# A change to a kernel

A Trainium2 kernel in raw Bass. Each change is traced through the code before it is run; then its result is given, and at the end why.

## The inputs

From the reference program:

~~~python
D_MODEL = 2048
BATCH = 1
SEQ = 256
DEPTH = 1
N_META = 16
GRID_W = 64
C_HY = 1024
HY_ORDER = 2
HY_EMB = 33
HY_HID = 64
SHORT_K = 3
C_FN = 1024
FN_GROUPS = 4
C_NA = 1024
NA_HEADS = 16
NA_HEAD_DIM = C_NA // NA_HEADS
NA_KH_MAX = 8
NA_KW = 16
NA_QB = 16
NA_KU = 32
N_BRANCH = 3
EPS = 1e-6
NEG_INF = -1e30
SPLIT_SIZES = ((HY_ORDER + 1) * C_HY, C_HY, C_FN, C_FN, 3 * C_NA, C_NA, N_BRANCH * D_MODEL)
N_IN = sum(SPLIT_SIZES)
kernel_name = 'hybrid_hyena_fnet_natten_encoder'
_drawn_inputs = setup_inputs
def setup_inputs(seed: int = 0) -> dict:
    key = jax.random.key(seed)
    ks = jax.random.split(key, 24)
    def nrm(k, shape, std):
        return std * jax.random.normal(k, shape, jnp.float32)
    L = SEQ + N_META
    decay0 = jnp.linspace(math.log(1e-2) / 1.5, math.log(1e-2) / 0.3, C_HY, dtype=jnp.float32)
    return {
        'x': nrm(ks[0], (BATCH, SEQ, D_MODEL), 1.0),
        'meta_tokens': nrm(ks[1], (N_META, D_MODEL), 1.0),
        'norm_g': 1.0 + nrm(ks[2], (DEPTH, D_MODEL), 0.02),
        'w_in': nrm(ks[3], (DEPTH, D_MODEL, N_IN), D_MODEL ** -0.5),
        'hy_conv_w': nrm(ks[4], (DEPTH, SHORT_K, (HY_ORDER + 1) * C_HY), SHORT_K ** -0.5),
        'hy_conv_b': nrm(ks[5], (DEPTH, (HY_ORDER + 1) * C_HY), 0.02),
        'hy_flt_w1': nrm(ks[6], (DEPTH, HY_EMB, HY_HID), HY_EMB ** -0.5),
        'hy_flt_b1': nrm(ks[7], (DEPTH, HY_HID), 0.1),
        'hy_flt_w2': nrm(ks[8], (DEPTH, HY_HID, HY_HID), HY_HID ** -0.5),
        'hy_flt_b2': nrm(ks[9], (DEPTH, HY_HID), 0.1),
        'hy_flt_w3': nrm(ks[10], (DEPTH, HY_HID, HY_HID), HY_HID ** -0.5),
        'hy_flt_b3': nrm(ks[11], (DEPTH, HY_HID), 0.1),
        'hy_flt_w4': nrm(ks[12], (DEPTH, HY_HID, HY_ORDER * 2 * C_HY), 0.5 * L ** -0.5),
        'hy_flt_freq': 1.0 + nrm(ks[13], (DEPTH, HY_HID), 0.1),
        'hy_decay': jnp.broadcast_to(decay0, (DEPTH, HY_ORDER, 2, C_HY)) + nrm(ks[14], (DEPTH, HY_ORDER, 2, C_HY), 0.1),
        'hy_skip': nrm(ks[15], (DEPTH, HY_ORDER, C_HY), 0.5),
        'na_rpb': nrm(ks[16], (DEPTH, NA_HEADS, 2 * NA_KH_MAX - 1, 2 * NA_KW - 1), 0.1),
        'na_meta_bias': nrm(ks[17], (DEPTH, NA_HEADS, N_META), 0.1),
        'w_branch_a': nrm(ks[18], (DEPTH, C_HY, D_MODEL), C_HY ** -0.5),
        'w_branch_b': nrm(ks[19], (DEPTH, C_FN, D_MODEL), C_FN ** -0.5),
        'w_branch_c': nrm(ks[20], (DEPTH, C_NA, D_MODEL), C_NA ** -0.5),
        'w_out': nrm(ks[21], (DEPTH, D_MODEL, D_MODEL), D_MODEL ** -0.5),
        'final_g': 1.0 + nrm(ks[22], (D_MODEL,), 0.02),
    }
def setup_inputs(seed=0):
    import zlib
    import numpy as np
    out = dict(_drawn_inputs(seed))
    spreads = {}
    factors = {'norm_g': 4.802,
     'hy_conv_b': 3.776,
     'na_rpb': 50.936,
     'na_meta_bias': 173.157,
     'final_g': 22.656}
    for name, (base, spread) in spreads.items():
        noise = np.random.default_rng([zlib.crc32(name.encode()), seed]).standard_normal(out[name].shape)
        drawn = base * np.exp(spread * noise) if base else spread * noise
        out[name] = jnp.asarray(drawn.astype(out[name].dtype))
    for name, factor in factors.items():
        out[name] = (out[name] * factor).astype(out[name].dtype)
    return out
~~~

## The kernel

This version passes the check below. Parts that the changes do not touch are left out, as marked.

~~~python
from contextlib import ExitStack
import math
import numpy as np
import concourse.bass as bass
from concourse import mybir
F32 = mybir.dt.float32
F32R = mybir.dt.float32r
ALU = mybir.AluOpType
ACT = mybir.ActivationFunctionType
D = 2048
L = 272
NM = 16
NG = L - NM
C = 1024
CC = 256
CH = C // CC
KT = D // 128
EPS = 1e-6
GRID_W = 64
KW = 16
HEADS = 16
HC = HEADS // CH
RPB_R, RPB_C = 15, 31
HID, EMB = 64, 33
# ... lines 25 to 33 left out
WB = 2 * CC
JW = D // WB
S2 = 18
W3 = W2 + JW * S2
NW = W3 + 4 * JW
# ... lines 39 to 49 left out
LAST = CH - 1
def slab_of(c, t):
    return EARLY + c * S1 + t
def bank_of(c, b):
    return 2 * (b % 2) if c >= 0 else 2 * (b == 9)
def halves_of(c, b):
    return 2 * (slab_of(c, 2 * b + 1) + 1) if c >= 0 else 2 * (4 if b == 9 else 2)
def blocks_read(c, name):
    before = 2 + c * NBLK + BLOCK_AT[name] + 1
    return before - 1 if c == LAST and name == "ngate" else before
# ... lines 60 to 99 left out
    te, to, tr = slice(NM, NM + 128), slice(NM + 128, L), slice(0, NM)
# ... lines 101 to 138 left out
def build(nc, x, meta, w_stream, filt_in, sym_in, fch_in, ftok_in, net_in, negt_in, mask_in, ident_in, params_in, w4,
# ... lines 140 to 151 left out
    stat = place("stat", [128, 16])
# ... lines 153 to 188 left out
    pT_lo = place("pT_lo", [128, 2, NG], F32R)
# ... lines 190 to 233 left out
    xin = place("xin", [128, 3, D])
    at[0] = attn_at
    net = place("net", [128, 3 * HID + 4 + L])
    mlpw, zt = net[:, 0:3 * HID + 4], net[0:EMB, 3 * HID + 4:]
# ... lines 238 to 256 left out
    h = place("h", [128, 2, D])
    fg = place("fg", [128, D])
    at[0] = m_end
    hg = place("hg", [128, 2, D])
    fsq = place("fsq", [128, 2, JW])
    fjunk = place("fjunk", [128, 2, D])
    CW, CB, SK, NGC = 0, 72, 96, 112
    with ExitStack() as ctx:
        ps = ctx.enter_context(nc.psum_tensor("ps", [128, 8, 512], F32))
        def sem(name):
            return ctx.enter_context(nc.semaphore(name))
        w_landed = [sem(f"w_landed{i}") for i in range(4)]
        hi_done = sem("hi_done")
        lo_done = sem("lo_done")
        half_used = sem("half_used")
        out_mm = sem("out_mm")
        mt_mm = sem("mt_mm")
        x_landed = [sem(f"x_landed{i}") for i in range(3)]
# ... lines 275 to 280 stand in the diff
        ident_landed = sem("ident_landed")
        small_landed = sem("small_landed")
        table_landed = {n: sem(f"{n}_landed") for n in ("filt", "sym", "fch", "ftok")}
        mask_landed = sem("mask_landed")
        w4_landed = sem("w4_landed")
        dec_landed = sem("dec_landed")
        hid_hi = sem("hid_hi")
        hid_done = sem("hid_done")
        w4hi_done = sem("w4hi_done")
        w4lo_done = sem("w4lo_done")
        mlp_mm = sem("mlp_mm")
        mlp_red = sem("mlp_red")
        mlp_sin = sem("mlp_sin")
        x_sq = sem("x_sq")
# ... lines 295 to 365 left out
        f_sq = sem("f_sq")
        f_var = sem("f_var")
        f_std = sem("f_std")
        f_rstd = sem("f_rstd")
        f_done = sem("f_done")
        f1_done = sem("f1_done")
        out_written = sem("out_written")
        pool_link = sem("pool_link")
        zeroed = sem("zeroed")
        dve_link = sem("dve_link")
        block = ctx.enter_context(nc.Block())
        SMALL = 10
        @block.sync
# ... lines 379 to 388 stand in the diff
                sp.dma_start(raw[:, w, :], w_stream[w]).then_inc(w_landed[w], 16)
            for w in range(4, NW):
                sp.wait_ge(half_used, 2 * (w - 3))
                sp.dma_start(raw[:, w % 4, :], w_stream[w]).then_inc(w_landed[w % 4], 16)
            sp.wait_ge(f_done, 1)
            sp.dma_start(out[0:128, :], hg[:, 0, :]).then_inc(out_written, 16)
            sp.wait_ge(f_done, 2)
            sp.dma_start(out[128:256, 0:D // 2], hg[:, 1, 0:D // 2]).then_inc(out_written, 16)
# ... lines 397 to 402 stand in the diff
            pool.dma_start(params[:, :], params_in).then_inc(small_landed, 16)
            pool.dma_start(negt[:, :], negt_in).then_inc(small_landed, 16)
            pool.dma_start(mask[:, :], mask_in).then_inc(mask_landed, 16)
            def load_filter(g):
                if g:
                    pool.wait_ge(h4_mm, 3 * g)
                    pool.wait_ge(env_done, 3 * g)
                for rows in (slice(0, HID), slice(HID, 2 * HID)):
                    pool.dma_start(w4s[rows, :, :].rearrange("p d n -> p (d n)"), w4[g]).then_inc(w4_landed, 16)
                pool.dma_start(absd[:, :, :].rearrange("p d n -> p (d n)"),
                               decay[g].partition_broadcast(128)).then_inc(dec_landed, 16)
            for stacked in (sd_rest[0:STACK, :, :].rearrange("p d n -> p (d n)"), uT_hi[0:STACK, 2, :],
# ... lines 415 to 428 left out
            def load_bias_rows(c):
                for s in range(2):
                    src = bass.AP(rpb.tensor, c * (HC * RPB_R * RPB_C) + ((5 - s) * RPB_C + KW - GRID_W),
                                  [[1, GRID_W], [RPB_R * RPB_C, HC], [1, RPB_W]])
                    pool.dma_start(rows_t[64 * s:64 * s + 64, :, :], src).then_inc(b_landed, 16)
                pool.dma_start(meta_t[:, :], mbias[bass.ds(c, 1), :].rearrange("a n -> (a n)").partition_broadcast(128)
                               ).then_inc(b_landed, 16)
            def make_bias(c):
                pool.wait_ge(b_landed, (c + 1) * 48)
                for hh in range(HC):
# ... lines 439 to 441 left out
                    msk = mask[:, :].rearrange("p (a k) -> p a k", a=1).broadcast_to([128, 6, GRID_W])
                    nc.gpsimd.tensor_tensor(grid, toeplitz, msk, ALU.add)
# ... lines 444 to 459 left out
            for c in range(LAST):
# ... lines 461 to 474 left out
            store_y(LAST, 0, ya_done)
            pool.wait_ge(inv_mm, 2 * CH)
            load_y(1, 16 * (3 * CH - 1))
            store_y(LAST, 2, yc_done)
# ... lines 479 to 483 left out
        def pair_of():
            order = [kind for j in range(JW) for kind in
                     [("gate", j, 0)] + [("turn", j - 1)] * (j > 0) + [("branch", j, 0)] +
                     [(what, j, b) for b in (1, 2) for what in ("gate", "branch")]]
            order += [("out", 0), ("turn", JW - 1)] + [("out", i) for i in range(1, JW)]
# ... lines 489 to 491 left out
        def _(pe):
            mm = nc.tensor.matmul
            def three(out_ap, a_hi, a_lo, b_hi, b_lo, first, last, skip=False):
                mm(out_ap, a_hi, b_hi, start=first, stop=False)
                mm(out_ap, a_hi, b_lo, start=False, stop=False)
                return mm(out_ap, a_lo, b_hi, start=False, stop=last)
            def stacked(out_ap, a, b, first, last):
                return mm(out_ap, a, b, start=first, stop=last)
            def mlp_matmul(layer):
                if layer == 0:
                    pe.wait_ge(first_landed, 32)
                else:
                    pe.wait_ge(mlp_sin, layer)
                for part in range(2):
                    rows = slice(HID * part, HID * part + HID)
                    if layer == 0:
                        ins = mm(ps[rows, 3, 0:HL], mlpw[0:EMB, 0:HID], zt[:, HL * part:HL * part + HL], start=True, stop=True)
                    else:
                        ins = mm(ps[rows, 3, 0:HL], mlpw[rows, HID * layer:HID * layer + HID], hid[rows, :], start=True, stop=True)
# ... lines 511 to 520 left out
            def make_h4(g, tt):
# ... lines 522 to 534 left out
                mm(out_ap, hid_s[:, p:p + n], w4_hi[:, :, :].rearrange("p d n -> p (d n)"), start=True, stop=False)
                mm(out_ap, hid_s[:, p:p + n], w4_lo[:, :, :].rearrange("p d n -> p (d n)"), start=False,
# ... lines 537 to 553 left out
            def filter_f(g):
                bank = 7
                pe.wait_ge(kx_evac, g + 1)
                for ri in range(2):
                    out_ap, wide_ap = (ps[0:n, bank, CC * ri:CC * ri + CC] for n in (NM, 3 * NM))
                    col, step = 512 + NM * ri, 4 * NM
                    mm(wide_ap, filt_hi[:, col:col + 3 * NM], sd_hi[:, 0, ri, :], start=True, stop=False)
                    mm(out_ap, filt_hi[:, col:col + NM], sd_lo[:, 0, ri, :], start=False, stop=False)
                    stacked(out_ap, filt_hi[0:STACK, FSTACK + col:FSTACK + col + NM], sd_rest[0:STACK, ri, :], False, False)
                    col += step
                    mm(out_ap, filt_hi[:, col:col + NM], sd_lo[:, 1, ri, :], start=False, stop=False)
                    last = mm(wide_ap, filt_hi[:, col:col + 3 * NM], sd_hi[:, 1, ri, :], start=False, stop=True)
# ... lines 566 to 595 left out
            def turn(src, bank):
                for t, (p, n) in enumerate(TOK):
                    for i in range(2):
                        dst = ps[:, bank, CC * t + 128 * i:CC * t + 128 * i + 128] if t < 2 else \
                            ps[0:n, bank + 1, 128 * i:128 * i + 128]
                        last = nc.tensor.transpose(dst, src[:, i, p:p + n], ident[:, :])
# ... lines 602 to 611 left out
            def forward_extra():
                for ri in range(2):
                    out_ap, wide_ap = (ps[0:n, 4, CC * ri:CC * ri + CC] for n in (NM, 3 * NM))
                    col, rest = 9 * L + NM * ri, 9 * L + 4 * NM + 3 * NM * ri
                    mm(wide_ap, sym_hi[:, col:col + 3 * NM], uT_hi[:, ri, :], start=True, stop=False)
                    mm(out_ap, sym_hi[:, col:col + NM], uT_lo[:, ri, :], start=False, stop=False)
                    last = stacked(wide_ap, sym_hi[0:STACK, rest:rest + 3 * NM], uT_hi[0:STACK, 2, :], False, True)
                last.then_inc(fwd_mm, 1)
            def wide_half(bank, ri, chans):
                for f in range(2):
                    back = 2 * L + 2 * L * f + L * ri
                    mm(ps[:, bank, 0:L], y_hi[:, f, ri, chans], sym_hi[:, back:back + L], start=f == 0, stop=False)
                    mm(ps[:, bank, 0:HL], y_lo[:, f, ri, chans], sym_hi[:, back:back + HL], start=False, stop=False)
# ... lines 625 to 642 left out
            def scores(hh):
                for a in range(2):
                    ks = slice(NM, NM + L) if a == 0 else slice(0, L)
                    q_both = q_two[:, hh, 128 * a:128 * a + 128]
                    mm(ps[:, 6 + a, 0:L], q_both, k_hi[:, hh, ks], start=True, stop=False)
                    last = mm(ps[:, 6 + a, 0:L], q_both, k_lo[:, hh, ks], start=False, stop=True)
# ... lines 649 to 658 left out
            def attend(hh):
                out_ap = ps[:, 7, NG:2 * NG]
                first, second = (v_two[:, HC * t + hh, :] for t in range(2))
                mm(out_ap, first, pT_hi[:, 0, :], start=True, stop=False)
                mm(out_ap, first, pT_lo[:, 0, :], start=False, stop=False)
                mm(ps[0:64, 7, NG:2 * NG], vT_rest[0:STACK, 64 * hh:64 * hh + 64], pT_rest[0:STACK, :], start=False, stop=False)
                mm(out_ap, second, pT_hi[:, 1, :], start=False, stop=False)
                mm(out_ap, second, pT_lo[:, 1, :], start=False, stop=True).then_inc(pv_mm, 1)
# ... lines 667 to 682 left out
                last.then_inc(n2_mm, 1)
            def wide_slab(w, pair, a_hi, a_lo, k0, count, p0):
                for kh in range(2):
                    pe.wait_ge(lo_done, 2 * w + kh + 1)
                    for tt in range(2):
                        toks = slice(p0 + 128 * tt, p0 + 128 * tt + 128)
                        for kk in range(2):
                            k = k0 + 2 * kh + kk
                            cols = slice(WB * kk, WB * kk + WB)
                            last = three(ps[:, pair + tt, :], a_hi[:, k, toks], a_lo[:, k, toks], w_hi[:, w % 2, kh, cols],
                                         w_lo[:, w % 4, kh, cols], k == 0, k == count - 1)
                        if tt == 0 and w >= W3 and k == count - 1:
# ... lines 695 to 700 stand in the diff
            pe.wait_ge(x_scaled, 1)
            pe.wait_ge(x1_scaled, 1)
            turn_x(range(4))
            first_slabs()
            proj_half(2, 2, 0, NM, 0)
            pe.wait_ge(mlp_red, 3)
            proj_half(2, 2, 0, NM, 1)
            pe.wait_ge(hid_done, 1)
            make_h4(0, 0)
            make_h4(0, 1)
            proj_half(3, 2, 1, NM, 0)
            make_h4(0, 2)
# ... lines 713 to 717 left out
            for c in range(CH):
                for t in range(S1):
                    name, _, n = BLOCKS[t // 2]
                    if t % 2 == 0:
                        pe.wait_ge(proj_read, 1 + c * NBLK + t // 2 - (c == LAST and name == "fgate"))
                    if c == LAST and name in ("fin", "fgate"):
# ... lines 724 to 808 left out
                    if c < LAST:
# ... lines 810 to 855 left out
            for j in range(JW):
# ... lines 857 to 884 left out
            for i in range(JW):
                pair = pair_free(("out", i))
                for q in range(4 if i < JW - 1 else 2):
# ... lines 888 to 890 left out
                    if i == 0 and q == 1:
                        turn_merged(JW - 1)
            last_slabs(pair)
        @block.scalar
        def _(act):
# ... lines 896 to 904 left out
            def square(t):
                n = TOK[t][1]
                act.wait_ge(x_landed[t], 16)
                if t < 2:
                    act.wait_ge(x_sq, t + 1)
                A(ps[0:n, 4:8, :].rearrange("p a n -> p (a n)"), xin[0:n, t, :], ACT.Square,
                  accum_out=stat[0:n, t:t + 1]).then_inc(x_sq, 1)
            def deviation(t, squares_):
                n = TOK[t][1]
                act.wait_ge(x_sq, squares_)
                A(stat[0:n, 8 + t:9 + t], stat[0:n, t:t + 1], ACT.Sqrt, scale=1.0 / D, bias=stat[0:n, 11:12]).then_inc(x_std, 1)
# ... lines 916 to 918 left out
            def turned_high(ks):
                for k in ks:
                    act.wait_ge(xt_mm, k + 1)
                    A(xn_hi[:, k, :], ps[:, 4 + k % 4, 0:L], ACT.Copy, scale=params[:, NGC + k:NGC + k + 1]).then_inc(xt_hi, 1)
            act.wait_ge(eps_set, 1)
            A(stat[:, 15:16], stat[:, 11:12], ACT.Sqrt)
# ... lines 925 to 958 left out
            for part in range(2):
                ins = A(hid_s[0:HID, HL * part:HL * part + HL], hid[HID * part:HID * part + HID, :], ACT.Copy)
            ins.then_inc(hid_hi, 1)
            act.wait_ge(zeroed, 1)
            def envelope(g, tt):
# ... lines 964 to 966 left out
                A(envel[0:n, m % 2, :, :], absd[0:n, :, :], ACT.Exp, scale=negt[0:n, tt:tt + 1]).then_inc(env_done, 1)
# ... lines 968 to 1024 left out
            def evac(c, name, b):
                bank = bank_of(c, b)
                act.wait_ge(half_used, halves_of(c, b))
                src = ps[:, bank:bank + 2, 0:L]
                src16 = ps[:, bank:bank + 2, 0:NG]
                if name in ("u", "x1", "x2"):
# ... lines 1031 to 1033 left out
                    for i in range(2):
                        ins = A(dst[:, i, p0:L], ps[:, bank + i, 0:L - p0], ACT.Identity,
                                bias=params[:, bass.ds(c * 2 + (CB + t0 + i), 1)],
                                scale=params[:, bass.ds(c * 2 + (CW + 24 + t0 + i), 1)])
                elif name == "q":
                    for hh in range(HC):
                        r = slice(64 * (hh % 2), 64 * (hh % 2) + 64)
                        ins = A(q_two[r, hh, :].rearrange("p (r n) -> p r n", r=4),
                                ps[r, bank + hh // 2, 0:NG].rearrange("p (r n) -> p r n", r=4)[:, :, ::-1], ACT.Copy, scale=0.125)
# ... lines 1043 to 1054 left out
                else:
# ... lines 1056 to 1060 left out
                    ins = A(gate[:, :, :], src16, ACT.Tanh, scale=0.5)
# ... lines 1062 to 1072 left out
            def attended(c, hh):
                r = slice(64 * (hh % 2), 64 * (hh % 2) + 64)
                low = slice(64 - 64 * (hh % 2), 128 - 64 * (hh % 2))
                act.wait_ge(pv_mm, c * HC + hh + 1)
                if hh < HC - 1:
                    act.wait_ge(pt_mm, c * HC + hh + 2)
                if c and hh < 2:
                    act.wait_ge(yc_done, c)
                A(o[r, hh // 2, :].rearrange("p (r n) -> p r n", r=4),
                  ps[low, 7, NG:2 * NG].rearrange("p (r n) -> p r n", r=4)[:, :, ::-1], ACT.Copy).then_inc(o_half, 1)
            def spectra(c, fs, order):
                for f in fs:
# ... lines 1085 to 1088 left out
                    if f == 2 and order == 1:
                        attended(c, 2)
# ... lines 1091 to 1096 left out
            def soft(c, hh):
                act.wait_ge(smax_done, c * HC + hh + 1)
                for a in range(2):
                    ins = A(sco[:, a, :], sco[:, a, :], ACT.Exp, bias=stat[:, 2 + a:3 + a], accum_out=stat[:, 4 + a:5 + a])
# ... lines 1101 to 1139 left out
            for c in range(0, CH):
                for t in range(S1):
# ... lines 1142 to 1144 left out
                    if t == 15:
                        attended(c, 3)
                        if c < LAST:
# ... lines 1148 to 1152 left out
                    if t % 2 and t not in (7, 15) and (c < LAST or t != 19):
# ... lines 1154 to 1161 left out
                    if t in (10, 12):
                        attended(c, (t - 10) // 2)
# ... lines 1164 to 1175 left out
                    if t in (16, 17) and c < LAST:
                        channels_high(c + 1, t == 17)
                    if c == LAST and t == 18:
                        split_branch(0)
                    if c == LAST and t == 19:
# ... lines 1181 to 1186 left out
            for j in range(JW):
# ... lines 1188 to 1195 left out
            def squares(i, tt):
                act.wait_ge(h_sum, 2 * i + tt + 1)
                A(fjunk[:, tt, WB * i:WB * i + WB], h[:, tt, WB * i:WB * i + WB], ACT.Square,
                  accum_out=fsq[:, tt, i:i + 1]).then_inc(f_sq, 1)
            A(stat[:, 12:13], ident[:, 0:1], ACT.Sqrt)
            for i in range(JW):
                for t in range(4):
                    if i == 0 and t == 1:
                        merged_high(JW - 1)
                    if W3 + 4 * i + t + 2 < NW:
                        split_both(W3 + 4 * i + t + 2)
                    if i and t < 2:
                        squares(i - 1, t)
# ... lines 1209 to 1215 stand in the diff
            act.wait_ge(f1_done, 1)
            act.dma_start(out[128:256, D // 2:], hg[:, 1, D // 2:]).then_inc(out_written, 16)
        @block.vector
        def _(dve):
            V = nc.vector
            def lo_part(dst, src, hi):
                return V.tensor_tensor(dst, src, hi.bitcast(F32), ALU.subtract)
            def split(w, part):
                dve.wait_ge(hi_done, 2 * w + part + 1)
                lo_part(w_lo[:, w % 4, part, :], raw[:, w % 4, 1024 * part:1024 * part + 1024],
                        w_hi[:, w % 2, part, :]).then_inc(lo_done, 1)
            def split_both(w):
# ... lines 1228 to 1231 left out
            def link(ins):
                turn.n += 1
                ins.then_inc(dve_link, 1)
                dve.wait_ge(dve_link, turn.n)
            def mlp_steps(layer, ns):
                c1 = float(np.float32(6.28125))
                c2 = float(np.float32(TWO_PI - c1))
                c3 = float(np.float32(TWO_PI - c1 - c2))
                for n in ns:
                    if n == 0:
                        dve.wait_ge(mlp_mm, layer + 1)
                        link(V.tensor_scalar(red[:, 0, :], ps[:, 3, 0:HL], mlpw[:, 3 * HID + layer:3 * HID + layer + 1],
                                             mlpw[:, 3 * HID + 3:3 * HID + 4], ALU.add, ALU.mult))
                    elif n == 1:
                        link(V.tensor_scalar(red[:, 1, :], red[:, 0, :], 1.0 / TWO_PI, MAGIC, ALU.mult, ALU.add))
                    elif n == 2:
                        link(V.tensor_scalar(red[:, 2, :], red[:, 1, :], -MAGIC, None, ALU.add))
                    elif n == 3:
                        link(V.scalar_tensor_tensor(red[:, 1, :], red[:, 2, :], -c1, red[:, 0, :], ALU.mult, ALU.add))
                    elif n == 4:
                        link(V.scalar_tensor_tensor(red[:, 3, :], red[:, 2, :], -c2, red[:, 1, :], ALU.mult, ALU.add))
                    elif n == 5:
                        link(V.scalar_tensor_tensor(red[:, 1, :], red[:, 2, :], -c3, red[:, 3, :], ALU.mult, ALU.add))
                    else:
                        V.tensor_scalar(red[:, 0, :], red[:, 1, :], CLAMP, -CLAMP, ALU.min, ALU.max).then_inc(mlp_red, 1)
            def deviation(t, nth):
                n = TOK[t][1]
                dve.wait_ge(x_std, nth)
                V.reciprocal(stat[0:n, 12 + t:13 + t], stat[0:n, 8 + t:9 + t]).then_inc(x_rstd, 1)
                dve.wait_ge(x_rstd, nth)
            def turned_low(ks):
                for k in ks:
                    dve.wait_ge(xt_hi, k + 1)
                    V.scalar_tensor_tensor(xn_lo[:, k, :], ps[:, 4 + k % 4, 0:L], params[:, NGC + k:NGC + k + 1],
                                           xn_hi[:, k, :].bitcast(F32), ALU.mult, ALU.subtract).then_inc(xt_lo, 1)
            def weights4_low(g):
                dve.wait_ge(w4hi_done, g + 1)
                lo_part(w4_lo[:, :, :], w4s[:, :, :], w4_hi[:, :, :]).then_inc(w4lo_done, 1)
            V.memset(stat[:, 11:12], EPS).then_inc(eps_set, 1)
# ... lines 1271 to 1282 stand in the diff
            dve.wait_ge(small_landed, 32)
            def split_rows(part, later):
                cols = slice(512 * later, 512 * later + 512)
                return lo_part(w_lo[:, 0, part, cols], raw[:, 0, 1024 * part:1024 * part + 1024][:, cols], w_hi[:, 0, part, cols])
            dve.wait_ge(hi_done, 1)
            split_rows(0, 0).then_inc(lo_done, 1)
            turned_low(range(1))
# ... lines 1290 to 1296 stand in the diff
            split_rows(1, 1).then_inc(later_lo, 1)
            turned_low(range(4, 5))
            split(1, 0)
            for k in range(5, 9):
                turned_low(range(k, k + 1))
                mlp_steps(1, range(2 * (k - 5), min(2 * (k - 5) + 2, 7)))
                if k == 6:
                    split(1, 1)
            turned_low(range(9, 12))
            split(2, 0)
            turned_low(range(12, 13))
            mlp_steps(2, range(2))
            turned_low(range(13, KT))
            mlp_steps(2, range(2, 7))
# ... lines 1311 to 1313 left out
            for part in range(2):
                cols = slice(HL * part, HL * part + HL)
                ins = lo_part(hid_s[HID:2 * HID, cols], hid[HID * part:HID * part + HID, :], hid_s[0:HID, cols])
            ins.then_inc(hid_done, 1)
            def sum_and_difference(g, tt):
# ... lines 1319 to 1321 left out
                if tt == 0:
                    link(V.memset(env[0:1, 1, :], 0.0))
                dve.wait_ge(h4_mm, m + 1)
                V.tensor_tensor(hm[0:n, :, :].rearrange("p d n -> p (d n)"), ps[0:n, 6 + (tt == 1), :],
                                env.rearrange("p d n -> p (d n)"), ALU.mult).then_inc(h4_read, 1)
# ... lines 1327 to 1329 left out
                V.tensor_tensor(sd[0:n, 0, :], hm[0:n, 0, :], hm[0:n, 1, :], ALU.add)
# ... lines 1331 to 1338 left out
            def sum_f(g):
                dve.wait_ge(kf_half, g + 1)
                rows = kspec[0:NM, g % 2, 2, :, :].rearrange("p r n -> p (r n)")
                V.tensor_tensor(rows, rows, ps[0:NM, 7, :], ALU.add).then_inc(kf_evac, 1)
            def both_bins(g):
# ... lines 1344 to 1348 left out
                link(V.tensor_tensor(mirrored, even, odd, ALU.subtract))
                V.tensor_tensor(even, even, odd, ALU.add).then_inc(k_done, 1)
            def filter_step(c, t, place_):
# ... lines 1352 to 1371 left out
                    if at_ == (5, 1):
                        both_bins(a)
                if c + 1 < CH:
                    b = 2 * c + 2
                    if at_ == (17, 0):
                        sum_and_difference(b, 0)
                    if at_ == (17, 1):
                        sd_low(b, 0)
                    if at_ == (17, 2):
                        sum_and_difference(b, 1)
                    if at_ == (18, 0):
                        sd_low(b, 1)
# ... lines 1384 to 1396 stand in the diff
                V.tensor_tensor(fi[:, :, 7:14], src[:, :, 129:136], fi[:, :, 7:14], ALU.subtract).then_inc(fi_done, 1)
            def fin_low(c):
                dve.wait_ge(fihi_done, c + 2)
                lo_part(fi_lo[:, :, :], fi[:, :, :], fi_hi[:, :, :]).then_inc(proj_read, 1)
            def evac(c, name, b):
                bank = bank_of(c, b)
                src = ps[:, bank:bank + 2, 0:L]
                src16 = ps[:, bank:bank + 2, 0:NG]
                if name == "v":
                    dve.wait_ge(half_used, halves_of(c, b))
                    V.tensor_copy(v[:, :, :], src).then_inc(proj_read, 1)
                    return
                dve.wait_ge(a_ev, copies_made(c, name))
                if name in ("u", "x1", "x2"):
                    dst = {"u": u, "x1": x1, "x2": x2}[name]
                    t0 = {"u": 0, "x1": 8, "x2": 16}[name]
                    def tap(j, i, to, frm):
                        return V.scalar_tensor_tensor(dst[:, i, to], ps[:, bank + i, frm],
                                                      params[:, bass.ds(c * 2 + (CW + 24 * j + t0 + i), 1)], dst[:, i, to],
                                                      ALU.mult, ALU.add)
                    p0 = L - BLOCKS[b][2]
                    tap(0, 0, slice(p0 + 1, L), slice(0, L - p0 - 1))
                    link(tap(0, 1, slice(p0 + 1, L), slice(0, L - p0 - 1)))
                    tap(2, 0, slice(p0, L - 1), slice(1, L - p0))
                    ins = tap(2, 1, slice(p0, L - 1), slice(1, L - p0))
                elif name == "q":
                    for hh in range(HC):
                        r, other = (slice(64 * ((hh + n) % 2), 64 * ((hh + n) % 2) + 64) for n in range(2))
                        ins = V.scalar_tensor_tensor(q_two[other, hh, :].rearrange("p (r n) -> p r n", r=4),
                                                     ps[r, bank + hh // 2, 0:NG].rearrange("p (r n) -> p r n", r=4)[:, :, ::-1], 0.125,
                                                     q_two[r, hh, :].rearrange("p (r n) -> p r n", r=4).bitcast(F32),
                                                     ALU.mult, ALU.subtract)
                elif name == "k":
# ... lines 1430 to 1435 left out
                    link(ins)
                    ins = V.tensor_copy(k_lo[:, :, L:L + NM], k_lo[:, :, 0:NM].bitcast(F32))
                else:
                    ins = V.scalar_tensor_tensor(gate[:, :, :], gate[:, :, :], 1.0, src16, ALU.add, ALU.mult)
# ... lines 1440 to 1444 left out
            def straight(c, f, order):
# ... lines 1446 to 1452 left out
                if f == 2:
                    dve.wait_ge(fx_half, c * 2 + order + 1)
                    link(V.tensor_tensor(extra[0:NM, :, :], extra[0:NM, :, :], bank, ALU.add))
# ... lines 1456 to 1458 left out
                V.tensor_tensor(prod[0:n, 0, :, :], bank, kspec[0:n, order, f, :, :], ALU.mult)
                return bank
            def crossed(f, order, bank):
                n = TOK[f][1]
                link(V.tensor_tensor(prod[0:n, 1, :, :], bank, kspec[0:n, order, f, ::-1, :], ALU.mult))
                V.tensor_tensor(prod[0:n, 2, 0, :], prod[0:n, 0, 0, :], prod[0:n, 0, 1, :], ALU.subtract)
                V.tensor_tensor(prod[0:n, 2, 1, :], prod[0:n, 1, 0, :], prod[0:n, 1, 1, :], ALU.add).then_inc(y_full, 1)
# ... lines 1466 to 1470 left out
            def fold(src):
                mirror = src[:, :, ::-1]
                V.tensor_tensor(folded[:, :, NM:NM + 128], src[:, :, 0:128], mirror[:, :, 0:128], ALU.add)
                V.tensor_tensor(folded[:, :, NM + 128:L], src[:, :, 0:128], mirror[:, :, 0:128], ALU.subtract)
                V.tensor_tensor(folded[:, :, 0:NM // 2], src[:, :, 128:HL], mirror[:, :, 128:HL], ALU.add)
                V.tensor_tensor(folded[:, :, NM // 2:NM], src[:, :, 128:HL], mirror[:, :, 128:HL],
                                ALU.subtract).then_inc(fold_done, 1)
            def unfold(c, src, skip, p0):
                even = prod[:, 0, :, 0:HL]
                link(V.tensor_copy(even, ps[:, 4:6, HL:L]))
                link(V.tensor_tensor(even, even, ps[:, 4:6, 0:HL], ALU.add))
                odd = ps[:, 4:6, L:L + HL]
                if p0:
                    odd = prod[:, 1, :, 0:HL]
                    link(V.tensor_copy(odd, ps[:, 6:8, HL:L]))
                    V.tensor_tensor(odd, odd, ps[:, 6:8, 0:HL], ALU.add)
                for i in range(2):
                    by = params[:, c * 2 + skip + i:c * 2 + skip + i + 1]
                    V.scalar_tensor_tensor(u[:, i, p0:HL], src[:, i, p0:HL], by, even[:, i, p0:HL], ALU.mult, ALU.add)
                    ins = V.scalar_tensor_tensor(u[:, i, HL:L][:, ::-1], src[:, i, HL:L][:, ::-1], by, even[:, i, :],
                                                 ALU.mult, ALU.add)
                link(ins)
                V.tensor_tensor(u[:, :, p0:HL], u[:, :, p0:HL], odd[:, :, p0:HL], ALU.add)
# ... lines 1494 to 1496 left out
            def biased(c, hh):
# ... lines 1498 to 1500 left out
                V.memset(stat[:, 11:12], 0.0)
                for a in range(2):
                    b0 = NM + 2 * GRID_W if a == 0 else 0
                    ins = V.tensor_tensor_reduce(sco[:, a, :], ps[:, 6 + a, 0:L], bias_t[:, hh, b0:b0 + L], 1.0, -3.0e38,
                                                 ALU.add, ALU.max, stat[:, 6 + a:7 + a])
                link(ins)
                V.tensor_scalar(stat[:, 2:4], stat[:, 6:8], -1.0, None, ALU.mult).then_inc(smax_done, 1)
            def normalized(c, hh):
                dve.wait_ge(exp_done, c * HC + hh + 1)
                link(V.reciprocal(stat[:, 8:10], stat[:, 4:6]))
                for a in range(2):
                    ins = V.tensor_scalar(sco[:, a, :], sco[:, a, :], stat[:, 8 + a:9 + a], None, ALU.mult)
# ... lines 1513 to 1517 left out
            def attended(c, hh):
                r = slice(64 * (hh % 2), 64 * (hh % 2) + 64)
                dve.wait_ge(o_half, c * HC + hh + 1)
                rows = o[r, hh // 2, :].rearrange("p (r n) -> p r n", r=4)
                V.tensor_tensor(rows, rows, ps[r, 7, NG:2 * NG].rearrange("p (r n) -> p r n", r=4)[:, :, ::-1],
                                ALU.add).then_inc(o_done, 1)
# ... lines 1524 to 1528 left out
                        lo_part(p2_lo[:, r, half], ps[:, 4 + r, half], p2_hi[:, r, half]).then_inc(n1_lo, 1)
                else:
                    dve.wait_ge(n1_hi, f * 3 + 3)
                    lo_part(p2_hi[64:64 + NM, 2, :], ps[0:NM, 4, 0:2 * FK], p2_hi[0:NM, 2, :]).then_inc(n1_lo, 1)
            def fourier_gated(f, gate_read):
                dve.wait_ge(n2_mm, f + 1)
                if f:
                    dve.wait_ge(y_written, f * 48)
                dve.wait_ge(proj_read, gate_read)
                V.scalar_tensor_tensor(ystage[:, :, :], ps[:, 4, :].rearrange("p (i n) -> p i n", i=2), 0.5,
                                       gate[:, :, :], ALU.mult, ALU.mult).then_inc(yb_done, 1)
            def split_branch(b):
                dve.wait_ge(bhi_done, b + 1)
# ... lines 1542 to 1547 stand in the diff
            sd_low(0, 0)
            sum_and_difference(0, 1)
            split(4, 0)
            sd_low(0, 1)
            sum_and_difference(0, 2)
            split(4, 1)
            sd_low(0, 2)
            split_both(5)
            dve.wait_ge(zeroed, 5)
            channels_low(0, False)
            evac(-1, "fgate", 9)
            for c in range(0, CH):
                for t in range(S1):
                    filter_step(c, t, 0)
                    if t in (9, 11):
# ... lines 1563 to 1570 stand in the diff
                        if c < LAST:
                            fin_low(c)
                        dve.wait_ge(inv_mm, c * 2 + 2)
                        unfold(c, x1, SK + 8, NM)
                    if t == 7:
                        evac(c, "v", 3)
                    split(slab_of(c, t) + 2, 1)
                    if t == 2:
                        dve.wait_ge(proj_read, blocks_read(c, "u"))
                        if c:
                            dve.wait_ge(t_mm, c * 3)
                        fold(u)
                    filter_step(c, t, 2)
# ... lines 1584 to 1587 left out
                    if t % 2 and t not in (7, 15) and (c < LAST or t != 19):
# ... lines 1589 to 1600 left out
                    if t in (8, 10, 12):
                        turned(c * HC + (t - 6) // 2, pt_hi, pt_lo, pT_lo[:, :, :], pT_hi[:, :, :], pT_rest, 6, NG, 32)
                    if t in (10, 12):
                        attended(c, (t - 10) // 2)
                    if t == 8:
                        turned_values(c)
                    if t == 9:
                        dve.wait_ge(inv_mm, c * 2 + 1)
                        unfold(c, u, SK, 0)
                        link(V.tensor_tensor(x1[:, :, :], x1[:, :, :], u[:, :, :], ALU.mult))
# ... lines 1611 to 1621 left out
                    if t == 13:
                        crossed(2, 1, straight(c, 2, 1))
                        turned(c * HC + 4, pt_hi, pt_lo, pT_lo[:, :, :], pT_hi[:, :, :], pT_rest, 6, NG, 32)
                        attended(c, 2)
                        spectrum_low(c, 2, 1)
                    if t == 15:
                        link(V.tensor_tensor(u[:, :, NM:L], u[:, :, NM:L], x2[:, :, NM:L], ALU.mult))
                        dve.wait_ge(y_written, c * 48 + 16)
                        V.scalar_tensor_tensor(ystage[:, :, :], u[:, :, NM:L], 0.5, gate[:, :, :], ALU.mult, ALU.mult).then_inc(ya_done, 1)
                    if t in (16, 17) and c < LAST:
                        channels_low(c + 1, t == 17)
                    if t == 17:
                        dve.wait_ge(y_written, c * 48 + 32)
                        dve.wait_ge(proj_read, blocks_read(c, "ngate"))
                        V.scalar_tensor_tensor(ystage[:, :, :], o[:, :, :], 0.5, gate[:, :, :], ALU.mult, ALU.mult).then_inc(yc_done, 1)
                    if t == 19 and c < LAST:
                        fourier_gated(c + 1, blocks_read(c, "fgate"))
                    if t == 18 and c == LAST:
                        split_branch(0)
                    if t == 19 and c == LAST:
# ... lines 1642 to 1651 left out
            def weighted(j, b):
# ... lines 1653 to 1656 left out
                if b == 0:
# ... lines 1658 to 1661 left out
                    V.tensor_tensor(msum[:, :, :], mgate[:, m % 2, :, :], ps[:, pair:pair + 2, :], ALU.mult).then_inc(br_read, 1)
                else:
                    V.tensor_tensor(mterm[:, :, :], mgate[:, m % 2, :, :], ps[:, pair:pair + 2, :], ALU.mult).then_inc(br_read, 1)
                    dve.wait_ge(br_read, m + 1)
                    ins = V.tensor_tensor(msum[:, :, :], msum[:, :, :], mterm[:, :, :], ALU.add)
                    if b == 1:
                        link(ins)
                    else:
                        ins.then_inc(msum_done, 1)
            for j in range(JW):
                for t in range(0 if j else 4, S2):
                    if j == 0 and t in (5, 7):
                        split_branch((t - 3) // 2)
                    split_both(W2 + S2 * j + t + 2)
                    if j == 0 and t == 4:
                        dve.wait_ge(half_used, 2 * (W2 + 4))
                        dve.wait_ge(xg_done, 1)
                        V.tensor_copy(xg_lo[:, :, :], xn_lo[:, :, NM:L].bitcast(F32)).then_inc(xg_done, 1)
                    if j and t == 2:
# ... lines 1681 to 1686 stand in the diff
                    dve.wait_ge(h_landed, 48)
                if tt == 0 or i == JW - 1:
                    dve.wait_ge(out_mm, i + tt + 1)
                else:
                    dve.wait_ge(half_used, 2 * (W3 + 4 * i + 4))
                V.tensor_tensor(h[:, tt, cols], h[:, tt, cols], ps[:, PAIR["out", i] + tt, :], ALU.add).then_inc(h_sum, 1)
                dve.wait_ge(h_sum, 2 * i + tt + 1)
                V.tensor_tensor(hg[:, tt, cols], h[:, tt, cols], fg[:, cols], ALU.mult).then_inc(hg_done, 1)
# ... lines 1695 to 1700 stand in the diff
                    if W3 + 4 * i + t + 2 < NW:
                        split_both(W3 + 4 * i + t + 2)
# ... lines 1703 to 1711 stand in the diff
            reciprocal_deviation(0)
            dve.wait_ge(hg_done, 2 * JW - 1)
            V.tensor_scalar(hg[:, 0, :], hg[:, 0, :], stat[:, 6:7], None, ALU.mult).then_inc(f_done, 1)
            add_block(JW - 1, 1)
            reciprocal_deviation(1)
            dve.wait_ge(hg_done, 2 * JW)
            V.tensor_scalar(hg[:, 1, 0:D // 2], hg[:, 1, 0:D // 2], stat[:, 7:8], None, ALU.mult).then_inc(f_done, 1)
def slab_stream(w_in, wa, wb, wc, wo):
    def slab(w, k0, c0):
        return w[k0:k0 + 1024, c0:c0 + CC].reshape(8, 128, 2, 128).transpose(1, 2, 0, 3).reshape(128, 8 * CC)
    turned = np.concatenate([np.arange(128), np.arange(CC - 1, 127, -1)])
    by_chunk = (np.arange(CH)[:, None] * CC + turned[None, :]).reshape(-1)
# ... lines 1724 to 1729 left out
    for j in range(JW):
        for b in BRANCHES:
            for q in range(4):
                merge.append(wide(w_in, 512 * q, 10 * C + D * b + WB * j))
# ... lines 1734 to 1738 left out
    for c in range(CH):
        for name, _, _ in BLOCKS:
            if name in ("fin", "fgate"):
                slabs += block(name, c + 1) if c < LAST else (merge[0:2] if name == "fin" else merge[2:4])
# ... lines 1743 to 1745 left out
    for j in range(JW):
# ... lines 1747 to 1750 left out
def kernel(x, meta_tokens, norm_g, w_in, hy_conv_w, hy_conv_b, hy_flt_w1, hy_flt_b1, hy_flt_w2, hy_flt_b2, hy_flt_w3,
# ... lines 1752 to 1759 left out
    arrays = {
        "x": host(x)[0],
        "meta": np.pad(host(meta_tokens).reshape(NM, D), ((0, 32 - NM), (0, 0))),
        "w_stream": slab_stream(host(w_in)[0], host(w_branch_a)[0], host(w_branch_b)[0], host(w_branch_c)[0], host(w_out)[0]),
        **{n + "_in": np.concatenate(t, axis=1) for n, t in tables.items()},
        "net_in": np.concatenate([np.pad(host(hy_flt_w1)[0], ((0, HID - EMB), (0, 0))), host(hy_flt_w2)[0], host(hy_flt_w3)[0],
                                  np.stack([host(hy_flt_b1)[0], host(hy_flt_b2)[0], host(hy_flt_b3)[0],
                                            host(hy_flt_freq)[0]], axis=1),
                                  np.pad(zT, ((0, HID - EMB), (0, 0)))], axis=1),
# ... lines 1769 to 1773 left out
        "w4": host(hy_flt_w4)[0].reshape(HID, 2, 2, CH, CC).transpose(3, 1, 0, 2, 4).reshape(NG_F, HID, 2 * CC),
# ... lines 1775 to 1782 left out
    out = nc.dram_tensor("out", [NG, D], F32, kind="ExternalOutput").ap()
    build(nc, out=out, **args)
    r = run_bass_kernel_spmd(nc, [arrays], core_ids=[0])
    return r.results[0]["out"].reshape(1, NG, D)
~~~

## The check

Each version is built for the chip and then run in the instruction-level simulator with its race detector on. The run must end, and the outputs must be finite and agree with the reference within bounds. A version can fail by a data race, a semaphore race, a deadlock, NaN or inf, wrong values, a read of memory that it has not written, or a refusal by the build. The simulator fills memory that was never written with NaN and refuses most reads of bytes that still belong to an earlier tile.

## Change 1, to the kernel above

~~~diff
--- before.py
+++ after.py
@@ -275,6 +275,7 @@
         first_landed = sem("first_landed")
         meta_scaled = sem("meta_scaled")
         meta_zeroed = sem("meta_zeroed")
+        spare_set = sem("spare_set")
         half_landed = sem("half_landed")
         later_hi = sem("later_hi")
         later_lo = sem("later_lo")
@@ -379,10 +380,10 @@
         def _(sp):
             sp.dma_start(xin[0:32, 2, :], meta).then_inc(x_landed[2], 16)
             sp.dma_start(xin[:, 0, :], x[0:128, :]).then_inc(x_landed[0], 16)
+            sp.dma_start(net[0:HID, :], net_in).then_inc(first_landed, 16)
+            sp.dma_start(net[HID:128, 0:3 * HID + 4], net_in[:, 0:3 * HID + 4]).then_inc(first_landed, 16)
             sp.dma_start(xin[:, 1, :], x[128:256, :]).then_inc(x_landed[1], 16)
             sp.dma_start(ident[:, :], ident_in).then_inc(ident_landed, 16)
-            sp.dma_start(net[0:HID, :], net_in).then_inc(first_landed, 16)
-            sp.dma_start(net[HID:128, 0:3 * HID + 4], net_in[:, 0:3 * HID + 4]).then_inc(first_landed, 16)
             sp.dma_start(raw[:, 0, 0:1024], w_stream[0][:, 0:1024]).then_inc(half_landed, 16)
             sp.dma_start(raw[:, 0, 1024:2048], w_stream[0][:, 1024:2048]).then_inc(w_landed[0], 16)
             for w in range(1, 4):
@@ -397,6 +398,8 @@
             sp.wait_ge(out_written, 48)
         @block.gpsimd
         def _(pool):
+            nc.gpsimd.memset(pT_lo[:, 0, 0:128].bitcast(F32), 1.0).then_inc(spare_set, 1)
+            pool.wait_ge(spare_set, 1)
             for n, rows in enumerate((slice(32, 64), slice(64, 128))):
                 nc.gpsimd.memset(xin[rows, 2, :], 0.0).then_inc(meta_zeroed, 1)
                 pool.wait_ge(meta_zeroed, n + 1)
@@ -695,6 +698,12 @@
                             last.then_inc(out_mm, 1)
                     last.then_inc(half_used, 1)
             mlp_matmul(0)
+            pe.wait_ge(spare_set, 1)
+            pe.wait_ge(x_sq, 3)
+            ones = pT_lo[:, 0:1, 0:128]
+            for n in range(4):
+                mm(ps[:, 2, :].rearrange("p (a n) -> p a n", a=4), ones[:, 0, :], ones.broadcast_to([128, 4, 128]),
+                   start=True, stop=True)
             pe.wait_ge(ident_landed, 16)
             pe.wait_ge(meta_zeroed, 2)
             pe.wait_ge(meta_scaled, 1)
@@ -1209,7 +1218,8 @@
             for tt in range(2):
                 squares(JW - 1, tt)
                 act.wait_ge(f_var, tt + 1)
-                A(stat[:, 8 + tt:9 + tt], stat[:, 4 + tt:5 + tt], ACT.Sqrt).then_inc(f_std, 1)
+                act.wait_ge(f_sq, 2 * JW - 1 + tt)
+                A(stat[:, 8 + tt:9 + tt], fsq[:, tt, JW - 1:JW], ACT.Sqrt, scale=1.0 / D, bias=stat[:, 4 + tt:5 + tt]).then_inc(f_std, 1)
             act.wait_ge(f_rstd, 2)
             act.wait_ge(hg_done, 2 * JW)
             A(hg[:, 1, D // 2:], hg[:, 1, D // 2:], ACT.Copy, scale=stat[:, 7:8]).then_inc(f1_done, 1)
@@ -1271,12 +1281,12 @@
             dve.wait_ge(x_landed[2], 16)
             V.tensor_tensor_reduce(ps[0:NM, 4:8, :].rearrange("p a n -> p (a n)"), xin[0:NM, 2, :], xin[0:NM, 2, :], 1.0, 0.0,
                                    ALU.mult, ALU.add, stat[0:NM, 2:3]).then_inc(x_sq, 1)
-            dve.wait_ge(first_landed, 32)
             deviation(2, 1)
             V.tensor_scalar(xin[0:NM, 2, :], xin[0:NM, 2, :], stat[0:NM, 14:15], None, ALU.mult).then_inc(meta_scaled, 1)
             deviation(0, 2)
             V.tensor_scalar(xin[:, 0, :], xin[:, 0, :], stat[:, 12:13], None, ALU.mult).then_inc(x_scaled, 1)
-            mlp_steps(0, range(5))
+            dve.wait_ge(first_landed, 32)
+            mlp_steps(0, range(6))
             deviation(1, 3)
             for cols in (slice(0, D // 2), slice(D // 2, D)):
                 V.tensor_scalar(xin[:, 1, cols], xin[:, 1, cols], stat[:, 13:14], None, ALU.mult).then_inc(x1_scaled, 1)
@@ -1290,7 +1300,7 @@
             dve.wait_ge(hi_done, 2)
             split_rows(1, 0).then_inc(lo_done, 1)
             turned_low(range(1, 3))
-            mlp_steps(0, range(5, 7))
+            mlp_steps(0, range(6, 7))
             turned_low(range(3, 4))
             split_rows(0, 1).then_inc(later_lo, 1)
             dve.wait_ge(later_hi, 1)
@@ -1384,13 +1394,15 @@
                         sum_and_difference(b, 2)
                     if at_ == (18, 1):
                         sd_low(b, 2)
-            def fold_fin(c, b):
+            def fin_mirrors(c, b):
                 dve.wait_ge(half_used, halves_of(c, b))
                 src = ps[:, bank_of(c, b):bank_of(c, b) + 2, 0:L]
                 mirror = src[:, :, ::-1]
                 V.tensor_copy(fi[:, :, NM + 128:L], mirror[:, :, 0:128])
                 link(V.tensor_copy(fi[:, :, 7:14], mirror[:, :, 128:135]))
                 V.tensor_copy(fi[:, :, 14:16], src[:, :, 0:137:136])
+            def fold_fin(c, b):
+                src = ps[:, bank_of(c, b):bank_of(c, b) + 2, 0:L]
                 V.tensor_tensor(fi[:, :, NM:NM + 128], src[:, :, 1:129], fi[:, :, NM + 128:L], ALU.add)
                 link(V.tensor_tensor(fi[:, :, 0:7], src[:, :, 129:136], fi[:, :, 7:14], ALU.add))
                 V.tensor_tensor(fi[:, :, NM + 128:L], src[:, :, 1:129], fi[:, :, NM + 128:L], ALU.subtract)
@@ -1542,6 +1554,7 @@
                 lo_part(yb_lo[:, b, :, :].rearrange("p k n -> p (k n)"), y_raw[:, PLACE[b], :],
                         yb_hi[:, b, :, :].rearrange("p k n -> p (k n)")).then_inc(blo_done, 1)
             split_both(3)
+            fin_mirrors(-1, 7)
             fold_fin(-1, 7)
             sum_and_difference(0, 0)
             fin_low(-1)
@@ -1563,8 +1576,10 @@
                         biased(c, (t - 7) // 2)
                     if t == 15:
                         if c < LAST:
+                            fin_mirrors(c, 7)
+                        attended(c, 3)
+                        if c < LAST:
                             fold_fin(c, 7)
-                        attended(c, 3)
                     split(slab_of(c, t) + 2, 0)
                     filter_step(c, t, 1)
                     if t == 15:
@@ -1681,6 +1696,10 @@
                         merged_low(j - 1)
                     if t % 6 == 5:
                         weighted(j, t // 6)
+            def other_blocks(tt):
+                dve.wait_ge(f_sq, 2 * JW - 2)
+                link(V.tensor_reduce(stat[:, tt:tt + 1], fsq[:, tt, 0:JW - 1], mybir.AxisListType.X, ALU.add))
+                V.tensor_scalar(stat[:, 4 + tt:5 + tt], stat[:, tt:tt + 1], 1.0 / D, EPS, ALU.mult, ALU.add).then_inc(f_var, 1)
             def add_block(i, tt):
                 cols = slice(WB * i, WB * i + WB)
                 if i == 0 and tt == 0:
@@ -1695,6 +1714,9 @@
             for i in range(JW):
                 for t in range(4):
                     if t == 3:
+                        if i == JW - 1:
+                            other_blocks(0)
+                            other_blocks(1)
                         add_block(i, 0)
                     if i == 0 and t == 1:
                         merged_low(JW - 1)
@@ -1703,9 +1725,6 @@
                 if i < JW - 1:
                     add_block(i, 1)
             def reciprocal_deviation(tt):
-                dve.wait_ge(f_sq, 2 * JW - 1 + tt)
-                link(V.tensor_reduce(stat[:, tt:tt + 1], fsq[:, tt, :], mybir.AxisListType.X, ALU.add))
-                V.tensor_scalar(stat[:, 4 + tt:5 + tt], stat[:, tt:tt + 1], 1.0 / D, EPS, ALU.mult, ALU.add).then_inc(f_var, 1)
                 dve.wait_ge(f_std, tt + 1)
                 V.reciprocal(stat[:, 6 + tt:7 + tt], stat[:, 8 + tt:9 + tt]).then_inc(f_rstd, 1)
                 dve.wait_ge(f_rstd, tt + 1)
~~~

### Trace

1. The hunks, in order.
 - New semaphore `spare_set`.
 - SP queue: the two `net` DMAs move ahead of `xin[:, 1, :]` and `ident`.
 - Pool: a memset of `pT_lo[:, 0, 0:128].bitcast(F32)` to 1.0, with an increment and a wait.
 - PE: four matmuls from `ones` into bank 2, after `spare_set` 1 and `x_sq` 3.
 - ACT tail: the Sqrt now reads `fsq[:, tt, JW - 1:JW]` with bias `stat[:, 4 + tt]`, and also waits on `f_sq`.
 - DVE start: the `first_landed` wait moves down, and MLP step 5 moves up.
 - DVE: `fold_fin` splits into `fin_mirrors` and `fold_fin`, with `attended(c, 3)` between them at t = 15.
 - DVE tail: `other_blocks` reduces three columns of `fsq` and increments `f_var`; `reciprocal_deviation` loses those lines.

2. DMA order. `first_landed` still receives two increments of 16, and PE and DVE both wait for 32, the full total, so neither takes a partial count. `x_landed` has one semaphore per slot. The Trainium skill's DMA page says that DMAs are ordered by completion semaphores only, so the new issue order changes no guarantee. Each destination has its own waited semaphore.

3. Does the delayed `dve.wait_ge(first_landed, 32)` expose a read? The instructions now ahead of it are `deviation(2, 1)`, the scale of `xin` slot 2, `deviation(0, 2)` and the scale of slot 0. They read `stat` and `xin`, not `net`. Step 0 of the MLP reads `mlpw[:, 3 * HID + layer]`; the wait stands right before it, and `mlp_mm` 1 is waited too. Closed.

4. MLP step 5 reads `red[:, 2, :]` and `red[:, 3, :]`, and writes `red[:, 1, :]`. Step 4 wrote row 3 and read row 1 through `link`, so it has finished. Step 5 is linked itself. Step 6 later reads row 1, writes row 0 and increments `mlp_red`. Steps 0 to 4 already used all four rows at this time, so no new row is touched. PE issues `mlp_matmul(0)` before the new waits, so the bank 3 result does not depend on them.

5. Warm-up matmuls: can `x_sq` 3 hang? DVE makes the first increment from the meta tile. ACT's `square(0)` waits for 1 and makes 2; `square(1)` waits for 2 and makes 3. None of them needs PE, and the increments form a chain, so the wait at 3 is met one way only. `spare_set` has one increment, from Pool's first instruction. No cycle.

6. Bank use. Squares scribble on banks 4 to 7 and `mlp_steps(0)` reads bank 3; the new output is bank 2. It is 4*128 = 512 fp32, exactly one bank. No printed ACT or DVE access to bank 2 comes before projection results there, which wait on `half_used` from later PE work. Each of the four matmuls has start and stop, and the outputs are never read. The printed projection routine `wide_slab` starts its own group at `k == 0`; the bodies of `first_slabs` and `proj_half` are left out. PE writes complete in program order by the skill's TensorE page.

7. Operands. `ones[:, 0, :]` is [128, 128] stationary; `ones.broadcast_to([128, 4, 128])` is [128, 4, 128] moving with a zero step, and the output is viewed as [128, 4, 128]. Counts agree at 512. Both are F32R from SBUF. The memset is Pool on SBUF, legal, and writes 128 fp32 per partition on all 128 partitions, precisely the bytes read. Values are 1.0, so the sum is 128, finite. Would the builder object to an F32R operand whose writer is an F32 view? No printed line decides it, and the Trainium skill does not say.

8. Could `pT_lo` share bytes with startup data? `net` is placed at `attn_at` after a reset, and `xin` comes from another pointer; the placements between are left out, so an overlap is not shown. Later writers of `pT_lo` are the `turned` calls at t = 8 and beyond. They follow PE transposes that come after the four matmuls in PE order, so the read is finished by then.

9. `fin_mirrors` then `fold_fin`. The first copy fills `fi[:, :, NM + 128:L]`, the second fills `7:14` and is linked, the third fills `14:16`. `fold_fin` reads `NM + 128:L` and `7:14`, both behind the link, and never `14:16`. It redefines `src` with the same bank; for the c = -1 call the two functions run back to back. For c = 0 at t = 15, `halves_of(0, 7)` is the wait on slab `slab_of(0, 15)`, done in `fin_mirrors`, and it covers the later reads. The bank is released only by `proj_read` in `fin_low`, after `fold_fin`.

10. Does `attended(c, 3)` between them deadlock? It waits `o_half` c*4 + 4, made by ACT's `attended(c, 3)`. On ACT at t = 15 that call is first, and the `c < LAST` part follows it, so ACT does not need `fi_done` before giving `o_half`. ACT needs `pv_mm` 4(c+1) there; DVE's call formerly followed only `fold_fin`, whose `fi_done` feeds the high half that ACT takes later. For c = LAST = 3 neither fin call runs. `attended` touches `o` and bank 7, neither `fi` nor the fin pair. No cycle appears.

11. Tail counts, JW = 4. ACT issues `squares(0..2, 0..1)` at i = 1..3, giving `f_sq` 6. `squares(2, 1)` needs `h_sum` 6, which DVE makes in `add_block(2, 1)` at the end of i = 2. DVE's wait for 2*4-2 = 6 at i = 3, t = 3 is therefore satisfiable. The last slab splits are at t = 0 and 1, already issued by DVE. `f_sq` 7 needs `h_sum` 7, which is after the DVE wait, so the six are the right six.

12. Tail data. The reduce reads columns 0 to 2 of `fsq`, all complete at 6; ACT later writes column 3, disjoint bytes. `stat[:, tt]` is linked before `stat[:, 4 + tt]` = sum/D + EPS. `f_var` reaches 1 and 2 in DVE order. ACT waits `f_var` tt + 1 and `f_sq` 7 + tt, so its own accumulator column has landed, then computes sqrt(sq3/D + sum012/D + EPS), the old value. EPS enters once.

13. Tail order. `reciprocal_deviation(0)` waits `f_std` 1; ACT needs `h_sum` 7, from `add_block(3, 0)`, already issued. ACT's tt = 1 needs `h_sum` 8, from `add_block(3, 1)`, which follows the first reciprocal. `f_std` 2 follows. Closed.

14. Every printed path keeps its order and its values. The riskiest new access is PE's read of `pT_lo`, ordered after its only early writer by `pe.wait_ge(spare_set, 1)`; unseen placement and the F32R view leave a little doubt. The forecast is a pass.

Verdict before the run: it passes the check (chance of passing: 84 in 100).

### Result

The version passed the check. It also gave the right result on a Trainium2 chip.

## Why change 1 passed

A near version read memory that it had not written, or went out of bounds:

~~~text
RuntimeError: Attempt to read data for sbuf tensor fi_102 (id: 59) accessed memory that's potentially conflicting with
  - xin_108 (line 144, 
~~~

From that version to this one:

~~~diff
--- before.py
+++ after.py
@@ -1555,4 +1555,5 @@
                         yb_hi[:, b, :, :].rearrange("p k n -> p (k n)")).then_inc(blo_done, 1)
             split_both(3)
+            fin_mirrors(-1, 7)
             fold_fin(-1, 7)
             sum_and_difference(0, 0)
~~~

The call `fin_mirrors(-1, 7)` just before `fold_fin(-1, 7)` keeps this version right. After the split, `fold_fin` no longer waits for the bank or fills the mirrors. Its first instruction reads `fi[:, :, NM + 128:L]`, columns 144 to 271, and its second reads `fi[:, :, 7:14]`. Before those two reads only `fin_mirrors` writes these columns, with two `tensor_copy` calls whose second is wrapped in `link`; `fold_fin` itself overwrites them only afterwards. It also holds `dve.wait_ge(half_used, halves_of(c, b))`, which is 4 for c = -1, and the copy into `fi[:, :, 14:16]`.

The near version lacks that one call, so the first use of `fi` is a read of bytes nobody wrote as `fi`. The message names `fi_102` as the tensor read and `xin_108` as a conflicting owner: the bytes still belonged to the startup tile. The message does not name the instruction; the first `tensor_tensor` of `fold_fin` is the likely one. The rule comes from the message and the checker: for most reads, bytes must be written under the name by which they are read. The calls at t = 15 could not help, since they come later. A chip would add whatever those bytes held (not run).

The trace in hindsight. The forecast was right. Step 9 decided it: it lists what each half of the split writes and reads, places the link before both reads, and notes that for c = -1 the two functions run back to back. It does not mention that `fi` shares bytes with `xin`. Steps 6, 7 and 8 left doubts over the bodies of `first_slabs` and `proj_half`, over the F32R operand written through an F32 view, and over placement. The pass shows that the build takes the operand and that the checker finds no conflict there. Step 14 ranked the `pT_lo` read as riskiest, while the near version failed at the `fi` read.

To carry over. When a function is split so that its wait and first writes move into a new helper, check every call of the old name, above all the first one before the loop. The helper must run ahead of it, because the helper now holds the wait and the first writes.
